# A change to a kernel

A Trainium2 kernel in raw Bass. Each change is traced through the code before it is run; then its result is given, and at the end why.

## The inputs

From the reference program:

~~~python
D_MODEL = 1024
BATCH = 1
SEQ = 512
DEPTH = 1
CHUNK = 64
Q_BLOCK = 128
HEAD_DIM = 64
N_HEADS_SB = 8
N_HEADS_FOX = 8
D_SB = N_HEADS_SB * HEAD_DIM
D_FOX = N_HEADS_FOX * HEAD_DIM
N_BRANCH = 2
IN_SIZES = (D_SB, D_SB, D_SB, D_SB,
            D_FOX, D_FOX, D_FOX, D_FOX,
            N_HEADS_FOX,
            N_BRANCH * D_MODEL)
D_IN = sum(IN_SIZES)
EPS = 1e-6
NEG_BIG = -1e30
N_MEM = 256
MIX_WIDTH = D_MODEL
DA_WIDTH = MIX_WIDTH // 2
CV_WIDTH = MIX_WIDTH - DA_WIDTH
DA_HEADS = 4
DA_VDIM = DA_WIDTH // DA_HEADS
DA_QKDIM = DA_VDIM // 2
ROT_DIM = DA_QKDIM // 4
ROPE_THETA = 500000.0
CV_KERNEL = 31
X_HEADS = 4
X_HEAD_DIM = D_MODEL // X_HEADS
D_FF = 2816
FFN_KERNEL = 3
Q_COLS = DA_HEADS * 2 * DA_QKDIM
K_COLS = DA_HEADS * 2 * DA_QKDIM
V_COLS = DA_HEADS * DA_VDIM
CV_COLS = 2 * CV_WIDTH
IN_COLS = Q_COLS + K_COLS + V_COLS + CV_COLS
_drawn_inputs = setup_inputs
def setup_inputs(seed=0):
    out = dict(first_inputs(seed))
    for name, value in second_inputs(seed + 1).items():
        if name != "x":
            out[name + "_2"] = value
    return out
def setup_inputs(seed=0):
    import zlib
    import numpy as np
    out = dict(_drawn_inputs(seed))
    spreads = {}
    factors = {'norm_g': 5.564,
     'b_gate': 8.0,
     'norm_mix_g_2': 3.1,
     'lam_q1_2': 8.0,
     'lam_k1_2': 2.839,
     'subln_g_2': 5.929,
     'cv_dw_b_2': 3.525,
     'cv_ln_g_2': 6.006,
     'cv_ln_b_2': 6.723,
     'norm_cross_g_2': 8.0,
     'norm_mem_g_2': 8.0,
     'norm_ffn_g_2': 3.988,
     'norm_final_g_2': 2.855}
    for name, (base, spread) in spreads.items():
        noise = np.random.default_rng([zlib.crc32(name.encode()), seed]).standard_normal(out[name].shape)
        drawn = base * np.exp(spread * noise) if base else spread * noise
        out[name] = __import__('jax').numpy.asarray(drawn.astype(out[name].dtype))
    for name, factor in factors.items():
        out[name] = (out[name] * factor).astype(out[name].dtype)
    return out
~~~

## The kernel

This version passes the check below. Parts that the changes do not touch are left out, as marked.

~~~python
from contextlib import ExitStack
import numpy as np
import concourse.bass as bass
from concourse import mybir
F32 = mybir.dt.float32
F32R = mybir.dt.float32r
BF16 = mybir.dt.bfloat16
I32 = mybir.dt.int32
ALU = mybir.AluOpType
ACT = mybir.ActivationFunctionType
AX_X = mybir.AxisListType.X
P = 128
T = 512
D = 1024
KC = 8
M = 256
EPS = 1e-6
NEG = -1e30
LAM_INIT = 0.2
U = 1024
# ... lines 21 to 30 left out
CONSTS = ["ident", "tri8", "m8", "o1024", "o128", "o512", "rot", "triu", "one"]
NCON = len(CONSTS) * 128 + 16
def constants():
    i = np.arange(128)
    c = {
        "ident": np.eye(128),
        "tri8": np.where(i[:, None] >= i[None, :], -8.0, 0.0),
        "m8": np.full((128, 128), -8.0),
        "o1024": np.full((128, 128), 2.0 ** -10),
        "o128": np.full((128, 128), 2.0 ** -7),
        "o512": np.full((128, 128), 2.0 ** -9),
        "triu": np.where(i[:, None] <= i[None, :], 1.0, 0.0),
        "one": np.ones((128, 128)),
    }
    rot = np.zeros((128, 128))
# ... lines 46 to 50 left out
    out = np.zeros((128, NCON), np.float32)
    for n, name in enumerate(CONSTS):
# ... lines 53 to 59 left out
    inv = np.power(np.float32(500000.0), -(np.arange(0, 16, 2, dtype=np.float32) / np.float32(16)))
# ... lines 61 to 65 left out
def masks():
    k = np.arange(128) % 64
    i = np.arange(128)
    out = np.zeros((128, 1024), np.float32)
    for g in range(2):
        row = (k + 64 * g)[:, None]
        out[:, g * 128:g * 128 + 128] = row == i[None, :]
        out[:, 256 + g * 128:384 + g * 128] = np.where(row >= i[None, :], NEG, 0.0)
        out[:, 512 + g * 128:640 + g * 128] = np.where(i[None, :] > row, NEG, 0.0)
    return out
class Queue:
    def __init__(self, name):
        self.name, self.n, self.items, self.seen, self.sem = name, 0, [], {}, None
    def __call__(self, f, *waits, sig=True):
        self.wait(*waits)
        self.items.append((f, self if sig else None, 1))
# ... lines 82 to 84 left out
    def wait(self, *waits):
        for w in waits:
# ... lines 87 to 92 left out
            if self.seen.get(src.name, 0) < n:
                self.seen[src.name] = n
                self.items.append((None, src, n))
    def dma(self, line, f, *waits):
        self.wait(*waits)
        line.n += 16
        self.items.append((f, line, 16))
        return (line, line.n)
# ... lines 101 to 108 left out
class Line:
    def __init__(self, name):
        self.name, self.n, self.sem = name, 0, None
class Temps:
    def __init__(self, tiles):
        self.tiles, self.i, self.last, self.held = tiles, 0, [None] * len(tiles), set()
    def take(self):
        k = self.i % len(self.tiles)
        self.i += 1
        assert k not in self.held
        self.held.add(k)
        return k, self.tiles[k], self.last[k]
    def give(self, k, *tokens):
        self.last[k] = list(tokens)
        self.held.discard(k)
def build(nc, args, order=None):
    names = []
    plan_only = order is None
# ... lines 127 to 133 stand in the diff
        if plan_only:
            return None
        nb = int(np.prod(shape[1:])) * (2 if dt == BF16 else 4)
        if offset is None:
            offset = off[0]
            off[0] += (nb + 31) // 32 * 32
        assert offset + nb <= 229344, (name, offset + nb)
        return nc.alloc_sbuf_tensor_at(name, list(shape), dt, offset=offset)
    with st:
# ... lines 143 to 145 left out
        HH = at("hh", [P, KC, T], F32R)
        HL = at("hl", [P, KC, T], F32R)
        n_tmp = 7
        TM = [at(f"tm{i}", [P, T], F32) for i in range(n_tmp)]
        con_raw = at("con_raw", [P, NCON], F32)
# ... lines 151 to 153 left out
        sm = at("sm", [P, 96], F32)
# ... lines 155 to 161 left out
        X = at("x", [P, KC, T], F32)
# ... lines 163 to 180 left out
        Kl = [at(f"kl{i}", [P, T], F32R) for i in range(2)]
# ... lines 182 to 184 left out
        FT = at("ft", [104, T], F32R)
        MA = at("ma", [P, U], F32, a1)
# ... lines 187 to 189 left out
        CT = at("ct", [P, T], F32)
        STb = at("stb", [P, T], F32)
        cp0 = off[0]
        CP = at("cp", [P, 4, T + 30], F32)
        ac0 = off[0]
        AC = at("ac", [P, 4, T], F32)
# ... lines 196 to 203 left out
        YF = at("yf", [P, 4, T], F32)
# ... lines 205 to 215 left out
        Oh = at("oh", [P, KC, T], F32R)
        Ol = at("ol", [P, KC, T], F32R)
        MTh = at("mth", [P, KC, M], F32R)
        MTl = at("mtl", [P, KC, M], F32R)
# ... lines 220 to 223 left out
        MRB = at("mrb", [P, M], F32)
        CPh = at("cph", [P, 2, T], F32R)
        CPl = at("cpl", [P, 2, T], F32R)
        MEMT = at("memt", [P, KC, M], F32, ymem)
        off[0] = b2
        NZ = 10
        ZH = at("zh", [P, NZ, T], F32R)
        ZL = at("zl", [P, NZ, T], F32R)
        CB = [at(f"cb{i}", [P, T + 2], F32) for i in range(4)]
        if not plan_only:
# ... lines 234 to 243 stand in the diff
        def con_r(name):
            o = CONSTS.index(name) * 128
            return conr[:, o:o + 128]
        CO = len(CONSTS) * 128
        def pcol(name, j=0, rows=P):
            return par_sb[0:rows, POFF[name] + j:POFF[name] + j + 1]
        def a_fn(o, i, func, *w, scale=1.0, bias=None, accum=None):
            def f(e):
                k = {} if accum is None else {"accum_out": accum()}
                k["scale"] = scale() if callable(scale) else scale
                if bias is not None:
                    k["bias"] = bias() if callable(bias) else bias
                return e.activation(o(), i(), func, **k)
            return act(f, *w)
        def tt(q, o, a, b, op, *w):
            return q(lambda e: e.tensor_tensor(o(), a(), b(), op), *w)
        def stt(o, a, s, b, op0, op1, *w):
            return dve(lambda e: e.scalar_tensor_tensor(
                o(), a(), s() if callable(s) else s, b(), op0, op1), *w)
        def ts(q, o, a, s1, s2, op0, op1, *w):
            def f(e):
                x1 = s1() if callable(s1) else s1
                x2 = s2() if callable(s2) else s2
                if op1 is None:
                    return e.tensor_scalar(o(), a(), x1, None, op0)
                return e.tensor_scalar(o(), a(), x1, x2, op0, op1)
            return q(f, *w)
        def cp(q, o, i, *w):
            return q(lambda e: e.tensor_copy(o(), i()), *w)
        def as32(f):
            return lambda: f().bitcast(F32)
        def split_ps(h, l, src, *w, scale=None):
            if scale is None:
                a = a_fn(h, src, ACT.Copy, *w)
                b = tt(dve, l, src, as32(h), ALU.subtract, a, *w)
            else:
                a = a_fn(h, src, ACT.Copy, *w, scale=scale)
                b = stt(l, src, scale, as32(h), ALU.mult, ALU.subtract, a, *w)
            return a, b
        def split_sb(h, l, src, *w, lo=None):
            a = cp(dve, h, src, *w)
            b = tt(lo or dve, l, src, as32(h), ALU.subtract, a, *w)
            return a, b
        state = {"dma": 0, "split": 0, "use": 0}
# ... lines 288 to 291 left out
        def send(j):
            s = j % raw_n
            raw_tok[j] = sp.dma(l_raw[s], lambda e, s=s, j=j: e.dma_start(RAW[s][:, :], units[j]),
# ... lines 295 to 298 left out
        def pump(j):
            read.add(j)
            while state["dma"] < len(order) and state["dma"] - raw_n in read:
                send(state["dma"])
                state["dma"] += 1
        def ahead():
            while state["split"] < len(order):
# ... lines 306 to 313 left out
                if j >= state["dma"]:
# ... lines 315 to 319 left out
                b = pool(lambda e, s=s, r=r: e.tensor_tensor(WL[s][:, :], RAW[r][:, :],
                                                             WH[s][:, :].bitcast(F32), ALU.subtract),
# ... lines 322 to 324 left out
                split_users.append(j)
                state["split"] += 1
                pump(j)
        def use(name):
            if plan_only:
                names.append(name)
# ... lines 331 to 338 left out
        def used(j, tok):
            spl_free[j] = tok
            if not plan_only:
                ahead()
        def use_raw(name):
            if plan_only:
# ... lines 345 to 364 left out
        class Chunk:
            def __init__(self, name, b, rh, rl, n=T, nk=KC, rtok=None, ks=None):
                self.a = (name, b, rh, rl, n, nk, rtok, ks or tuple(range(nk)))
            def half(self, part):
                name, b, rh, rl, n, nk, rtok, order_k = self.a
                if part == 0:
                    self.u = use(name)
                    s, ta, tb, j = self.u
                    pe.wait(bank[b])
                s, ta, tb, j = self.u
                ks = order_k[:nk // 2] if part == 0 else order_k[nk // 2:]
                tok = None
                for k in ks:
                    lh = lambda k=k, s=s: WH[s][:, k * 128:(k + 1) * 128]
                    ll = lambda k=k, s=s: WL[s][:, k * 128:(k + 1) * 128]
                    rt = rtok(k) if rtok else (None, None)
                    o = lambda b=b, n=n: PS[b][:, 0:n]
                    mm(o, lh, lambda k=k: rh(k), k == order_k[0], False, ta, rt[0])
                    mm(o, lh, lambda k=k: rl(k), False, False, rt[1])
                    tok = mm(o, ll, lambda k=k: rh(k), False, k == order_k[-1], tb, sig=k == order_k[-1])
                if part == 1:
                    used(j, tok)
                    self.tok = tok
                return tok
            def both(self):
                self.half(0)
                return self.half(1)
# ... lines 392 to 394 left out
        def hproj(name, b, **kw):
            return Chunk(name, b, *h_r, rtok=lambda k: h_tok[k], **kw)
        if not plan_only:
            t_par = sp.dma(l_par, lambda e: e.dma_start(par_sb[:, :], par))
# ... lines 399 to 401 left out
            t_con = sp.dma(l_con, lambda e: e.dma_start(con_raw[:, :], con))
# ... lines 403 to 405 left out
        else:
            t_con = t_par = None
            t_x = [None, None]
        t_conr = cp(dve, lambda: conr[:, :], lambda: con_raw[:, :], t_con)
        tmps = Temps(TM)
# ... lines 411 to 430 left out
        def square(src, *w, n=T, scale=1.0, q=None):
# ... lines 432 to 443 left out
            def add(b, ones, first, last):
                out_ = lambda: PS[b][:, 0:n]
# ... lines 446 to 489 left out
        def mod_step(part, k, tok):
            r, tr, j = use_raw(("ada", part, k))
            if k == 0:
                tok = ts(dve, lambda: MA[:, :], lambda: RAW[r][:, :], lambda: pcol("c", k), None,
                         ALU.mult, None, tr, t_par, tok)
            else:
                tok = stt(lambda: MA[:, :], lambda: RAW[r][:, :], lambda: pcol("c", k),
                          lambda: MA[:, :], ALU.mult, ALU.add, tr, tok)
            used_raw(j, tok)
            return tok
# ... lines 500 to 511 left out
        tok = None
# ... lines 513 to 515 left out
        tok = m
# ... lines 517 to 605 left out
        def qk_a(h):
            c, r, p = h // 2, 64 * (h % 2), (h // 2) % 2
            later = []
            for i in (3, 2, 1, 0):
# ... lines 610 to 627 left out
                x4 = ts(dve, s2, o, 0.125, 0.0, ALU.mult, ALU.max, m, w2)
                x1 = stt(s1, s2, -16.0, o, ALU.mult, ALU.add, x4, w1)
                x2 = a_fn(s1, s1, ACT.Exp, x1, scale=0.125)
                bank[b] = [x1, x4]
                later.append((i, n, o2, s1, s2, x2, x4, k1, k2))
            for i, n, o2, s1, s2, x2, x4, k1, k2 in later:
                x3 = a_fn(s1, s1, ACT.Ln, x2, bias=1.0)
                x5 = tt(dve, s2, s2, s1, ALU.add, x3, x4)
# ... lines 636 to 641 left out
        def mid_a(h):
            for i in (3, 2, 1, 0):
# ... lines 644 to 652 left out
                k1, t1, w1 = tmps.take()
# ... lines 654 to 679 left out
        def f_steps():
            fc = Chunk(("f", 0), 1, *h_r, rtok=lambda k: h_tok[k])
            def fin():
                m = fc.half(1)
                k1, t1, w1 = tmps.take()
# ... lines 685 to 687 left out
                x0 = ts(dve, s2, lambda: PS[1][0:8, :], lambda: pcol("b_forget", 0, 8), None, ALU.add, None,
                        m, w2, t_par)
                bank[1] = [x0]
                x1 = a_fn(s1, s2, ACT.Abs, x0, w1)
                x2 = a_fn(s1, s1, ACT.Exp, x1, scale=-1.0)
                x3 = a_fn(s1, s1, ACT.Ln, x2, bias=1.0)
                x4 = ts(dve, s2, s2, 0.0, None, ALU.min, None, x1)
                x5 = tt(dve, s2, s2, s1, ALU.subtract, x3, x4)
# ... lines 696 to 698 left out
                x6 = cp(dve, lambda: t1[:, 0:32], lambda: PS[1][:, 0:32], m, x5)
                bank[1] = [x6]
                for n in range(4):
                    for b in range(n + 1):
                        m = mm(lambda n=n: PS[1][0:8, 128 * n:128 * n + 128], lambda b=b: t1[:, 8 * b:8 * b + 8],
                               lambda b=b, n=n: con_f("triu" if b == n else "one"), b == 0, b == n, x6, sig=True)
                x7 = ts(dve, s2, lambda: PS[1][0:8, :], -8.0, None, ALU.mult, None, m)
                x8 = cp(dve, lambda: FT[0:8, :], s2, x7, t_fz)
                x9 = tt(dve, s1, s2, lambda: FT[0:8, :].bitcast(F32), ALU.subtract, x8, m)
                x10 = cp(dve, lambda: FT[32:40, :], s1, x9)
                cp(dve, lambda: FT[64:72, :], lambda: FT[0:8, :].bitcast(F32), x8)
                x10 = cp(dve, lambda: FT[96:104, :], lambda: FT[32:40, :].bitcast(F32), x10)
                tmps.give(k1, x10)
                tmps.give(k2, x9)
                bank[1] = [x7]
                f_tok[0] = x10
            return [lambda: fc.half(0), fin]
# ... lines 716 to 736 left out
        def softmax_tile(b, n, scale, t, w, tw):
# ... lines 738 to 741 left out
            x1 = dve(lambda e: e.tensor_reduce(col(cm)(), PS[b][:, 0:n], AX_X, ALU.max, negate=True), w, tw)
            x2 = ts(dve, col(cb), col(cm), scale, None, ALU.mult, None, x1)
            x3 = a_fn(lambda: t[:, 0:n], lambda: PS[b][:, 0:n], ACT.Exp, x2, tw, scale=scale, bias=col(cb),
                      accum=col(cs))
            return x3, (col(cs), col(cr))
        softmax_tile.n = 0
        def softmax_sum(x3, cols):
            cs, cr = cols
            return dve(lambda e: e.reciprocal(cr(), cs()), x3), cr
        pt_tok, pt2 = {}, {}
        def turn(b, nj, t, dh, dl, ready, wfree):
            for j in range(nj):
                m = pe(lambda e, j=j: e.transpose(PS[b][:, 128 * j:128 * j + 128], t[:, 128 * j:128 * j + 128],
                                                  con_f("ident")), ready, t_con, bank[b])
# ... lines 756 to 759 left out
        def sel(h):
            r = 64 * (h % 2)
            return conr[r:r + 40, CO + h:CO + h + 1].to_broadcast([40, 128])
        def qk_b(h):
            c, r, p = h // 2, 64 * (h % 2), (h // 2) % 2
            later = []
            for i in range(4):
# ... lines 767 to 774 left out
                k1, t1, w1 = tmps.take()
                x3, cols = softmax_tile(b, n, 0.125, t1, m, w1)
                later.append((i, n, k1, t1, x3, cols))
            for i, n, k1, t1, x3, cols in later:
                x4, rc = softmax_sum(x3, cols)
                x5 = ts(dve, lambda t1=t1, n=n: t1[:, 0:n], lambda t1=t1, n=n: t1[:, 0:n], rc, None, ALU.mult,
                        None, x4)
                pt_tok[i] = (k1, t1, x3, x5)
            q_free[p] = m
        def mid_b(h):
            for i in range(4):
                k1, t1, x3, x5 = pt_tok[i]
                m, a, l = turn(2 + i, i + 1, t1, lambda i=i: PTh[:, 0:i + 1, 128 * i:128 * i + 128],
                               lambda i=i: PTl[:, 0:i + 1, 128 * i:128 * i + 128], [x5, x3], pt_free[0])
                tmps.give(k1, m)
                pt2[i] = (a, l)
        def pv_b(h):
# ... lines 792 to 795 left out
                lh = lambda j=j: VBh[:, j, c * 128:(c + 1) * 128]
                ll = lambda j=j: VBl[:, j, c * 128:(c + 1) * 128]
                w = [[list(pt2[i]) for i in range(4)], list(vb[j]), bank[b]]
                m = mm3(o, lh, ll, lambda j=j: PTh[:, j, 128 * j:T], lambda j=j: PTl[:, j, 128 * j:T],
                        j == 0, j == 3, wh=w, sig=j == 3)
            pt_free[0] = m
# ... lines 802 to 807 stand in the diff
            c = h // 2
# ... lines 809 to 814 stand in the diff
                    run(steps, max(0, len(steps) - 2))
                qk_b(h + 1)
            m = pv_b(h)
            t = gate_y(h, m, VAh, VAl, pv_done)
# ... lines 819 to 825 stand in the diff
        if not plan_only:
            t_xr = sp.dma(l_x2, lambda e: e.dma_start(X[:, :, :], xin), pv_done)
        def half_unit(name, b0, rh, rl, rtok, n=T):
            s, ta, tb, j = use(name)
            toks = []
            for g in range(2):
                pe.wait(bank[b0 + g])
                for k in range(4):
                    lh = lambda k=k, g=g, s=s: WH[s][:, k * 256 + g * 128:k * 256 + g * 128 + 128]
                    ll = lambda k=k, g=g, s=s: WL[s][:, k * 256 + g * 128:k * 256 + g * 128 + 128]
                    o = lambda g=g: PS[b0 + g][:, :]
                    tok = mm3(o, lh, ll, lambda k=k: rh(k), lambda k=k: rl(k), k == 0, k == 3,
                              wh=[ta, rtok(k)[0]], wl=[tb, rtok(k)[1]], sig=k == 3)
                toks.append(tok)
# ... lines 840 to 846 left out
        for u in range(4):
            ta = half_unit(("oa", u), 0, lambda k: YAh[:, k, :], lambda k: YAl[:, k, :], lambda k: ya_tok[k])
            tb = half_unit(("ob", u), 2, lambda k: VAh[:, k, :], lambda k: VAl[:, k, :], lambda k: yb_tok[k])
            for g in range(2):
                f = 2 * u + g
                ms = []
                for x in range(2):
                    b = 4 + 2 * g + x
                    tok = hproj(("g", 8 * x + f), b).both()
                    h_read[0] = tok
                    k1, t1, w1 = tmps.take()
                    sg = a_fn(lambda t1=t1: t1[:, :], lambda b=b: PS[b][:, :], ACT.Sigmoid, tok, w1, t_par,
                              bias=lambda x=x, f=f: pcol("b_gate", 8 * x + f))
                    bank[b] = [sg]
                    yb_, ty = (g, ta[g]) if x == 0 else (2 + g, tb[g])
                    pr = tt(dve, lambda t1=t1: t1[:, :], lambda t1=t1: t1[:, :], lambda yb_=yb_: PS[yb_][:, :],
                            ALU.mult, sg, ty)
                    bank[yb_] = [pr]
                    ms.append((k1, t1, pr))
                (k1, t1, p1), (k2, t2, p2) = ms
                s_ = tt(dve, lambda t1=t1: t1[:, :], lambda t1=t1: t1[:, :], lambda t2=t2: t2[:, :], ALU.add,
# ... lines 868 to 870 left out
                tmps.give(k1, hi, lo)
                tmps.give(k2, s_)
                mg_tok[f] = (hi, lo)
        x_rd = [None] * KC
        x_tok = [None] * KC
        def residual(f, b, tok, gname, gate=None, wx=None, both=False):
            if gate is None:
                x = tt(dve, lambda: X[:, f, :], lambda: PS[b][:, :], lambda: X[:, f, :], ALU.add, tok, wx,
                       x_rd[f])
            else:
                x = stt(lambda: X[:, f, :], lambda: PS[b][:, :], gate, lambda: X[:, f, :], ALU.mult, ALU.add,
                        tok, wx)
            bank[b] = [x]
            if gname:
                g = (lambda: sm[:, 40 + f:41 + f]) if both else (lambda: pcol(gname, f))
                hi = a_fn(lambda: HH[:, f, :], lambda: X[:, f, :], ACT.Copy, x, h_read[0], scale=g)
                lo = stt(lambda: HL[:, f, :], lambda: X[:, f, :], g, lambda: HH[:, f, :].bitcast(F32),
                         ALU.mult, ALU.subtract, hi)
                h_tok[f] = (hi, lo)
            sq, add = square(lambda: X[:, f, :], x)
            x_rd[f] = [sq, hi] if gname else [sq]
            x_tok[f] = x
            if both:
                sq2, add2 = square(lambda: X[:, f, :], x, scale=lambda: pcol("final_g", f))
                x_rd[f].append(sq2)
                def adds(b_, ones, first, last):
                    add(b_, ones, first, last)
                    return add2(6, ones, first, last)
                return adds
# ... lines 900 to 909 stand in the diff
                               both=both)
# ... lines 911 to 958 stand in the diff
        x2_, c2_ = root_cols(6, st_tok, raw=True)
        rc2 = lambda: sm[:, 64:68]
        x2 = tt(dve, rc2, c1_, c1_, ALU.mult, x1)
        x2 = tt(dve, rc2, rc2, c2_, ALU.mult, x2, x2_)
        x3 = a_fn(rc2, rc2, ACT.Sqrt, x2, bias=eps)
        x3 = dve(lambda e: e.reciprocal(rc2(), rc2()), x3)
        t_rc = tt(dve, rc2, rc2, c1_, ALU.mult, x3)
        m = spread(7, rc2, t_rc)
        t_rb = cp(dve, rb, lambda: PS[7][:, :], m)
        bank[7] = [t_rb]
        m = spread(6, c1_, x1)
        t_r1 = cp(dve, r1, lambda: PS[6][:, :], m)
        bank[6] = [t_r1]
        for f in range(KC):
            xf = lambda f=f: X[:, f, :]
            x_new = stt(xf, xf, lambda f=f: pcol("final_g", f), r1, ALU.mult, ALU.mult, t_r1, x_rd[f])
        free1 = st_tok
        t_c2 = tt(dve, lambda: CT[:, :], lambda: CT[:, :], rb, ALU.mult, x11, t_rb)
        t_s2 = tt(dve, lambda: STb[:, :], lambda: STb[:, :], rb, ALU.mult, x8, t_rb)
        t_pad = pool(lambda e: e.memset(CP[:, :, 0:30], 0.0), free1)
# ... lines 979 to 989 stand in the diff
            xc = a_fn(lambda t2=t2: t2[:, :], lambda t2=t2: t2[:, :], ACT.Sigmoid, xb)
            xd = tt(dve, lambda j=j: CP[:, j, 30:30 + T], lambda t1=t1: t1[:, :], lambda t2=t2: t2[:, :],
                    ALU.mult, xa, xc, free1)
            tmps.give(k1, xd)
            tmps.give(k2, xd)
            cp_tok[j] = xd
# ... lines 996 to 999 left out
        def tap(j, x):
            w = lambda: pcol("cv_dw_w_2", 4 * x + j)
            o = lambda: AC[:, j, :]
            i = lambda: CP[:, j, x:x + T]
            if x == 0:
                conv_last[j] = ts(dve, o, i, w, lambda: pcol("cv_dw_b_2", j), ALU.mult, ALU.add, cp_tok[j], t_pad,
                                  free1, t_par)
            else:
                if j < 2:
                    conv_last[j] = stt(o, i, w, o, ALU.mult, ALU.add, conv_last[j])
                else:
                    v = cv_n[0] % 2
                    cv_n[0] += 1
                    a = a_fn(lambda: CV[v][:, :], i, ACT.Copy, cv_free_[v], cp_tok[j], t_pad, scale=w)
                    conv_last[j] = tt(pool, o, o, lambda: CV[v][:, :], ALU.add, a, conv_last[j])
                    cv_free_[v] = conv_last[j]
        for j0 in (0, 1):
            for x in range(31):
                for j in (j0, j0 + 2):
                    conv_steps.append(lambda j=j, x=x: tap(j, x))
        v2 = vproj("dv", V2h, V2l, free1, scale=lambda t: (lambda: sm[:, 64 + t:65 + t]), stok=t_rc)
# ... lines 1021 to 1024 left out
        def d_steps(h):
            p = h % 2
            out_ = []
            for b, nm, dh, dl, dt in ((0, "dq", DQh, DQl, dq_tok), (1, "dk", DKh, DKl, dk_tok)):
                ch = Chunk((nm, h), b, *h_r, rtok=lambda k: h_tok[k])
                def second(b=b, ch=ch, dh=dh, dl=dl, dt=dt):
                    m = ch.half(1)
# ... lines 1032 to 1034 left out
                    k1, t1, w1 = tmps.take()
                    x1 = tt(dve, lambda: t1[:, :], ps, lambda: CT[:, :], ALU.mult, m, w1, t_c2)
                    mm(ps, lambda: con_r("rot"), lambda: RTh[:, :], True, False, hi, lo, x1, t_conr)
                    m2 = mm(ps, lambda: con_r("rot"), lambda: RTl[:, :], False, True, lo, sig=True)
                    rt_free[0] = m2
                    k2, t2, w2 = tmps.take()
                    x2 = tt(dve, lambda: t2[:, :], ps, lambda: STb[:, :], ALU.mult, m2, w2, t_s2)
                    bank[b] = [x2]
                    x3 = tt(dve, lambda: t2[:, :], lambda: t2[:, :], lambda: t1[:, :], ALU.add, x2, x1)
                    dt[h] = split_sb(lambda: dh[p][:, :], lambda: dl[p][:, :], lambda: t2[:, :], x3, dq_free[p])
                    tmps.give(k1, x3)
                    tmps.give(k2, dt[h][1])
                out_ += [lambda ch=ch: ch.half(0), second]
            return out_
# ... lines 1049 to 1051 left out
        def qk_d(n_):
            h, i = n_ // 4, n_ % 4
            p, n = h % 2, 128 * (i + 1)
            got = []
            for c in range(2):
# ... lines 1057 to 1064 left out
                k1, t1, w1 = tmps.take()
                x3, cols = softmax_tile(b, n, 0.125, t1, m, w1)
                got.append((k1, t1, x3, cols))
                bank[b] = [x3]
                run(conv_steps, 2)
            at_tok[n_] = got
            if i == 3:
                dq_free[p] = m
        def join_d(n_):
# ... lines 1074 to 1079 left out
            x5 = a_fn(n1, n1, ACT.Copy, e1, r1, scale=c1)
            x6 = ts(dve, c2, c2, lambda: sm[:, 24:25], None, ALU.mult, None, r2, t_nl)
            x7 = stt(n2, n2, c2, n1, ALU.mult, ALU.add, x6, x5, e2)
            tmps.give(k1, x7)
            at_tok[n_] = (k2, t2, x7)
        def turn_d(n_):
            i = n_ % 4
            k2, t2, x7 = at_tok[n_]
            o = 128 * (i % 2)
            m, a, l = turn(6, i + 1, t2, lambda: ATh[:, 0:i + 1, o:o + 128], lambda: ATl[:, 0:i + 1, o:o + 128],
                           [x7], at_free[0])
            tmps.give(k2, m)
            at_tok[n_] = (a, l)
        def pv_d(s):
            h, half = s // 2, s % 2
            b = 7
            js = 2 * half + 2
            for j in range(js):
                o0 = max(0, 128 * j - 256 * half)
# ... lines 1099 to 1104 left out
            x = a_fn(lambda: YF[:, h, 256 * half:256 * half + 256], lambda: PS[b][:, 0:256], ACT.Copy, m, x_new, t_rb)
# ... lines 1106 to 1118 left out
        def ln_diff(j):
            ln[j] = tt(dve, lambda: AC[:, j, :], lambda: PS[0][:, :], lambda: AC[:, j, :], ALU.subtract, ln["m"])
# ... lines 1121 to 1126 left out
        def ln_out(j):
            k1, t1, w1 = late_t.take()
            s1 = lambda: t1[:, :]
            x1 = stt(s1, lambda: AC[:, j, :], -1.0, lambda: PS[1][:, :], ALU.mult, ALU.mult, ln["s"], ln[j], w1)
            x2 = a_fn(s1, s1, ACT.Silu, x1, t_par, scale=lambda: pcol("cv_ln_g_2", j),
                      bias=lambda: pcol("cv_ln_b_2", j))
            yc_tok[j] = split_sb(lambda: YCh[:, j, :], lambda: YCl[:, j, :], s1, x2, [conv_last[x] for x in range(4)],
                                 lo=pool)
            bank[1] = [x1]
            late_t.give(k1, *yc_tok[j])
# ... lines 1137 to 1143 left out
        def sub_out(h, b):
            r_, c_ = sub[h]
            m = spread(b, c_, r_)
            k1, t1, w1 = late_t.take()
            s1 = lambda: t1[:, :]
            x1 = stt(s1, lambda: YF[:, h, :], lambda: sm[:, 25:26], lambda: PS[b][:, :], ALU.mult, ALU.mult, m,
                     t_sg, w1)
            bank[b] = [x1]
            yd_tok[h] = split_sb(lambda: YDh[:, h, :], lambda: YDl[:, h, :], s1, x1, dq_free[0], lo=pool)
            late_t.give(k1, *yd_tok[h])
# ... lines 1154 to 1164 left out
        late = {10: [lambda: sub_sum(0, 0), lambda: sub_sum(1, 1), lambda: sub_out(0, 0), lambda: sub_out(1, 1)],
# ... lines 1166 to 1168 left out
                14: [lambda: sub_sum(2, 0), lambda: wo2[0].half(0), lambda: sub_out(2, 0), lambda: wo2[1].half(0)],
                15: [lambda: wo2[2].half(0), lambda: wo2[3].half(0)]}
# ... lines 1171 to 1191 left out
                sq_free[1] = [sq_free[1], *cv_free_]
            if n == 15:
                m = pv_d(7)
        h_read[0] = dq_last[0]
        sub_late = [lambda: sub_sum(3, 0), lambda: sub_out(3, 0)]
        att_done = m
        for f in sub_late:
# ... lines 1199 to 1204 stand in the diff
        t_mem = None
        if not plan_only:
            t_mem = sp.dma(l_mem, lambda e: e.dma_start(MEMT[:, :, :], memin), free2)
        for k in range(KC):
            _, add = square(lambda k=k: MEMT[:, k, :], t_mem, n=M)
            s_ = add(6, "o1024", k == 0, k == KC - 1)
        a, r_ = root(lambda: MRB[:, :], 6, s_, n=M)
        m_tok = [None] * KC
        for k in range(KC):
            k1, t1, w1 = tmps.take()
            s1 = lambda t1=t1: t1[:, 0:M]
            x1 = stt(s1, lambda k=k: MEMT[:, k, :], lambda k=k: pcol("norm_mem_g_2", k), lambda: MRB[:, :],
                     ALU.mult, ALU.mult, r_, w1)
            m_tok[k] = split_sb(lambda k=k: MTh[:, k, :], lambda k=k: MTl[:, k, :], s1, x1, free2)
            tmps.give(k1, m_tok[k][1])
        mem_read = x1
# ... lines 1221 to 1224 left out
        def c_steps(h):
            p = h % 2
            out_ = []
            for g in range(2):
                f = 2 * h + g
                ch = Chunk(("ck", f), g, *m_r, rtok=lambda k: m_tok[k], n=M)
                def fin(f=f, g=g, ch=ch):
                    m = ch.half(1)
# ... lines 1233 to 1235 left out
                out_ += [lambda ch=ch: ch.half(0), fin]
            def vals():
                for u in range(2):
                    s, ta, tb, j = use(("cv", h, u))
                    for mt in range(2):
# ... lines 1241 to 1249 left out
                            mm(o, lh, rh, k == 0, False, ta, list(m_tok[k]))
                            mm(o, lh, rl, False, False, tb)
                            tok = mm(o, ll, rh, False, k == 7, sig=kk == 3)
                        if u == 1:
                            cv_tok[h, mt] = split_ps(lambda mt=mt: CVh[p][:, mt, :], lambda mt=mt: CVl[p][:, mt, :],
                                                     lambda mt=mt: PS[mt][:, 0:256], tok, cv_free[p])
# ... lines 1256 to 1273 stand in the diff
        def qk_c(h):
            p = h % 2
            later = []
            for i in range(4):
                b = 2 + i
                for g in range(2):
# ... lines 1280 to 1284 left out
                k1, t1, w1 = tmps.take()
                x3, cols = softmax_tile(b, M, 1.0 / 16, t1, m, w1)
                bank[b] = [x3]
                later.append((i, k1, t1, x3, cols))
            for i, k1, t1, x3, cols in later:
                x4, rc = softmax_sum(x3, cols)
                x5 = ts(dve, lambda t1=t1: t1[:, 0:M], lambda t1=t1: t1[:, 0:M], rc, None, ALU.mult, None, x4, x3)
                ct_tok[i] = (k1, t1, x5)
            ck_free[p] = m
            qk_c.last = m
        def mid_c(h):
            for i in range(4):
                k1, t1, x5 = ct_tok[i]
                m, a, l = turn(2 + i, 2, t1, lambda i=i: CPh[:, :, 128 * i:128 * i + 128],
                               lambda i=i: CPl[:, :, 128 * i:128 * i + 128], [x5], cp_free[0])
                tmps.give(k1, m)
# ... lines 1301 to 1325 left out
            mid_c(h)
            run(steps, 3)
            if h < 3:
                run(steps, 99)
                qk_c(h + 1)
            pv_c(h, q_done)
# ... lines 1332 to 1337 stand in the diff
        cb_n = [0]
# ... lines 1339 to 1345 stand in the diff
            bank[b] = [x1]
            k1, t1, w1 = tmps.take()
            s1 = lambda: t1[:, :]
            x2 = a_fn(s1, lambda: CB[q][:, 2:2 + T], ACT.Copy, x1, w1, scale=lambda: pcol("ffn_dw_w_2", 88 + f))
            x3 = stt(s1, lambda: CB[q][:, 1:1 + T], lambda: pcol("ffn_dw_w_2", 44 + f), s1, ALU.mult, ALU.add, x2,
                     cb_tok[q])
            x4 = stt(s1, lambda: CB[q][:, 0:T], lambda: pcol("ffn_dw_w_2", f), s1, ALU.mult, ALU.add, x3)
            cb_free[q] = x4
            return k1, t1, x4
        def up(n):
            s = n % NZ
            k1, t1, x1 = conv3(n, 2 * (n % 2))
            g = a_fn(lambda: t1[:, :], lambda: t1[:, :], ACT.Silu, x1)
            k2, t2, x2 = conv3(22 + n, 2 * (n % 2) + 1)
            z = tt(dve, lambda: t2[:, :], lambda: t2[:, :], lambda: t1[:, :], ALU.mult, g, x2)
            z_tok[n] = split_sb(lambda: ZH[:, s, :], lambda: ZL[:, s, :], lambda: t2[:, :], z, z_free.get(s), free3,
                                lo=pool)
            tmps.give(k1, z)
            tmps.give(k2, *z_tok[n])
        def down(g, last):
            add = None
            nk = min(8, 22 - 8 * g)
            for f in range(KC):
                b = 4 + f % 2
                zz = [(8 * g + k) % NZ for k in range(nk)]
                tok = Chunk(("down", g, f), b, lambda k: ZH[:, zz[k], :], lambda k: ZL[:, zz[k], :], nk=nk,
                            rtok=lambda k: z_tok[8 * g + k]).both()
# ... lines 1373 to 1376 left out
                else:
                    xf = lambda f=f: X[:, f, :]
                    x = tt(dve, xf, lambda b=b: PS[b][:, :], xf, ALU.add, tok, x_rd[f])
# ... lines 1380 to 1384 left out
        for n in range(9):
            up(n)
        down(0, False)
        for n in range(9, 17):
            up(n)
        down(1, False)
        for n in range(17, 22):
            up(n)
        st_tok = down(2, True)
        a, t_rb = root(rb, 7, st_tok)
        for f in range(KC):
            x = stt(lambda f=f: X[:, f, :], lambda f=f: X[:, f, :], lambda f=f: pcol("norm_final_g_2", f), rb,
                    ALU.mult, ALU.mult, t_rb, x_rd[f])
            if not plan_only:
                t_out = sp.dma(l_out, lambda e, f=f: e.dma_start(out[f * 128:(f + 1) * 128, :], X[:, f, :]), x)
        if plan_only:
            return names
        sp.wait(t_out)
        assert state["use"] == len(order) and state["dma"] == len(order), state
        for q in (pe, act, dve, pool, sp):
            q.sem = st.enter_context(nc.semaphore("s_" + q.name))
        for l in lines:
            l.sem = st.enter_context(nc.semaphore(l.name))
        with nc.Block() as block:
# ... lines 1409 to 1412 left out
            block.sync(lambda e: sp.emit(e))
    return names
def pack_units(order, w):
    def cols(a, c0, n=128, k0=0, nk=8):
        blk = a[128 * k0:128 * (k0 + nk), c0:c0 + n]
        if blk.shape[1] < n:
            blk = np.concatenate([blk, np.zeros((blk.shape[0], n - blk.shape[1]), blk.dtype)], axis=1)
        return blk.reshape(nk, 128, n).transpose(1, 0, 2).reshape(128, nk * n)
    win, wada, wsb, wfox, wout = w["w_in"][0], w["w_ada"][0], w["w_o_sb"][0], w["w_o_fox"][0], w["w_out"][0]
    win2, wout2, wcq, wckv, wco = w["w_in_2"][0], w["w_out_2"][0], w["w_cq_2"][0], w["w_ckv_2"][0], w["w_co_2"][0]
    wup, wdown = w["w_up_2"][0], w["w_down_2"][0]
    res = np.zeros((len(order), 128, U), np.float32)
    for n, u in enumerate(order):
# ... lines 1426 to 1451 left out
        elif k == "cq":
# ... lines 1453 to 1459 left out
        elif k == "up":
# ... lines 1461 to 1465 left out
def pack_params(w):
    res = np.zeros((128, NPAR), np.float32)
    for name, n in PARAMS:
        a = np.asarray(w[name])
        o = POFF[name]
        if name == "b_forget":
            res[0:8, o] = a.reshape(8)
        elif name == "cv_dw_w_2":
            res[:, o:o + n] = a.reshape(31, 4, 128).transpose(2, 0, 1).reshape(128, n)
        elif name == "ffn_dw_w_2":
            res[:, o:o + n] = a.reshape(3, 44, 128).transpose(2, 0, 1).reshape(128, n)
        else:
            res[:, o:o + n] = a.reshape(n, 128).T
    return res
def kernel(**inputs):
    import concourse.bacc as bacc
    from concourse.bass_utils import run_bass_kernel_spmd
    w = {k: np.asarray(v) for k, v in inputs.items()}
# ... lines 1484 to 1489 stand in the diff
        "xin": np.ascontiguousarray(w["x"][0].T.reshape(KC, 128, T).transpose(1, 0, 2)),
        "memin": np.ascontiguousarray(w["mem_2"][0].T.reshape(KC, 128, M).transpose(1, 0, 2)),
        "posin": np.ascontiguousarray(np.broadcast_to(w["positions_2"][0], (128, T))),
        "lamin": np.ascontiguousarray(np.broadcast_to(np.concatenate(
            [w[n][0] for n in ("lam_q1_2", "lam_k1_2", "lam_q2_2", "lam_k2_2")]), (128, 256))),
    }
    nc = bacc.Bacc("TRN2", target_bir_lowering=False, num_devices=1)
    args = [nc.dram_tensor(n, a.shape, mybir.dt.from_np(a.dtype), kind="ExternalInput").ap()
            for n, a in arrays.items()]
    args.append(nc.dram_tensor("out", (D, T), F32, kind="ExternalOutput").ap())
    build(nc, args, order)
    r = run_bass_kernel_spmd(nc, [arrays], core_ids=[0])
    return np.ascontiguousarray(r.results[0]["out"].T).reshape(1, T, D)
~~~

## The check

Each version is built for the chip and then run in the instruction-level simulator with its race detector on. The run must end, and the outputs must be finite and agree with the reference within bounds. A version can fail by a data race, a semaphore race, a deadlock, NaN or inf, wrong values, a read of memory that it has not written, or a refusal by the build. The simulator fills memory that was never written with NaN and refuses most reads of bytes that still belong to an earlier tile.

## Change 1, to the kernel above

~~~diff
--- before.py
+++ after.py
@@ -127,7 +127,7 @@
     raw_n = 4
     spl_n = 4
     if not plan_only:
-        units, par, con, msk, xin, memin, posin, lamin, out = args
+        units, gate_w, par, con, msk, xin, memin, posin, lamin, out = args
     st = ExitStack()
     off = [16512]
     def at(name, shape, dt, offset=None):
@@ -234,10 +234,10 @@
             PS = [nc.alloc_psum_tensor(f"ps{i}", [P, T], F32) for i in range(8)]
         pe, act, dve, pool, sp = (Queue(n) for n in ("pe", "act", "dve", "pool", "sp"))
         l_raw = [Line(f"l_raw{i}") for i in range(raw_n)]
-        l_mk0, l_mk1, l_x, l_xb, l_x2, l_mem, l_con, l_par, l_pos, l_lam, l_out = (
-            Line(n) for n in ("l_mk0", "l_mk1", "l_x", "l_xb", "l_x2", "l_mem", "l_con", "l_par", "l_pos", "l_lam", "l_out"))
+        l_mk0, l_mk1, l_x, l_xb, l_x2, l_g0, l_g1, l_mem, l_con, l_par, l_pos, l_lam, l_out = (
+            Line(n) for n in ("l_mk0", "l_mk1", "l_x", "l_xb", "l_x2", "l_g0", "l_g1", "l_mem", "l_con", "l_par", "l_pos", "l_lam", "l_out"))
         l_msk = [l_mk0, l_mk1]
-        lines = l_raw + l_msk + [l_x, l_xb, l_x2, l_mem, l_con, l_par, l_pos, l_lam, l_out]
+        lines = l_raw + l_msk + [l_x, l_xb, l_x2, l_g0, l_g1, l_mem, l_con, l_par, l_pos, l_lam, l_out]
         def con_f(name, w=128):
             o = CONSTS.index(name) * 128
             return con_raw[:, o:o + w]
@@ -802,6 +802,25 @@
             return m
         yb_tok = {}
         gate_tok = pv_done
+        def gate_load(k, tok):
+            got = []
+            for x, line in enumerate((l_g0, l_g1)):
+                k1, t1, w1 = tmps.take()
+                tr = None
+                if not plan_only:
+                    tr = sp.dma(line, lambda e, t1=t1, x=x: e.dma_start(t1[:, :], gate_w[k, :, T * x:T * x + T]), w1, tok)
+                got.append((k1, t1, tr))
+            return got
+        def gate_add(k, got, tok):
+            for x, (k1, t1, tr) in enumerate(got):
+                o = lambda x=x: MA[:, T * x:T * x + T]
+                i = lambda t1=t1: t1[:, :]
+                if k == 0:
+                    tok = ts(dve, o, i, lambda: pcol("c", k), None, ALU.mult, None, tr, tok)
+                else:
+                    tok = stt(o, i, lambda: pcol("c", k), o, ALU.mult, ALU.add, tr, tok)
+                tmps.give(k1, tok)
+            return tok
         qk_b(0)
         steps = []
         for h in range(8):
@@ -809,6 +828,7 @@
             if h % 2 == 0:
                 steps += q_steps("b", c + 1) if c < 3 else []
             mid_b(h)
+            got = gate_load(h, gate_tok)
             run(steps, 1)
             if h < 7:
                 if h % 2 == 1:
@@ -819,7 +839,7 @@
             if t:
                 yb_tok[c] = t
             run(steps, 2 if h % 2 == 0 else 9)
-            gate_tok = mod_step(2, h, gate_tok)
+            gate_tok = gate_add(h, got, gate_tok)
         pv_done = m
         t_gate, _ = mod_end(2, gate_tok, 0)
         t_xr = None
@@ -900,10 +920,12 @@
             return add
         def out_chunks(name, rh, rl, rtok, banks, ks=None):
             return [Chunk((name, f), banks[f % len(banks)], rh, rl, rtok=rtok, ks=ks) for f in range(KC)]
-        def out_proj(chunks, gname, gate=None, wx=None, both=False, lead=0):
+        def out_proj(chunks, gname, gate=None, wx=None, both=False, lead=0, hook=None):
             add = None
             for f in range(KC):
                 tok = chunks[f].half(1) if f < lead else chunks[f].both()
+                if hook and f == 3:
+                    hook()
                 if add:
                     add(7, "o1024", f == 1, False)
                 add = residual(f, chunks[f].a[1], tok, gname, gate=(lambda f=f: gate(f)) if gate else None, wx=wx,
@@ -911,48 +933,53 @@
             warm(ACT.Sqrt)
             return add(7, "o1024", False, True)
         mg_read = (pe, pe.n)
-        kp, tp, wp = tmps.take()
-        ka, tag, wa = tmps.take()
-        kk_, tk, wk = tmps.take()
-        kl, tl, wl_ = tmps.take()
-        if plan_only:
-            t_pos = t_lam = None
-        else:
-            t_pos = sp.dma(l_pos, lambda e: e.dma_start(tp[:, :].bitcast(I32), posin), wp)
-            t_lam = sp.dma(l_lam, lambda e: e.dma_start(tl[:, 0:256], lamin), wl_)
-        C1 = 6.28125
-        C2 = float(np.float32(np.round((2 * np.pi - C1) * 2 ** 20) / 2 ** 20))
-        C3 = float(2 * np.pi - C1 - C2)
-        MAGIC = 12582912.0
-        ang, kr, pv_ = lambda: tag[:, :], lambda: tk[:, :], lambda: tp[:, :]
-        x0 = cp(dve, ang, lambda: tp[:, :].bitcast(I32), t_pos, wa)
-        x1 = ts(dve, ang, ang, lambda: con_raw[:, CO + 8:CO + 9], None, ALU.mult, None, x0, t_con)
-        x2 = ts(dve, kr, ang, float(1 / (2 * np.pi)), MAGIC, ALU.mult, ALU.add, x1, wk)
-        x3 = ts(dve, kr, kr, MAGIC, None, ALU.subtract, None, x2)
-        x4 = stt(ang, kr, -C1, ang, ALU.mult, ALU.add, x3)
-        x5 = stt(ang, kr, -C2, ang, ALU.mult, ALU.add, x4)
-        x6 = stt(ang, kr, -C3, ang, ALU.mult, ALU.add, x5)
-        x7 = ts(dve, ang, ang, -3.1415925, 3.1415925, ALU.max, ALU.min, x6)
-        x8 = a_fn(lambda: STb[:, :], ang, ACT.Sin, x7, mg_read)
-        x9 = a_fn(kr, ang, ACT.Abs, x7)
-        x10 = ts(dve, kr, kr, -1.0, float(np.pi / 2), ALU.mult, ALU.add, x9)
-        x11 = a_fn(lambda: CT[:, :], kr, ACT.Sin, x10, mg_read)
-        tmps.give(kp, x0)
-        tmps.give(ka, x8, x9)
-        tmps.give(kk_, x11)
-        x0 = tt(dve, lambda: tl[:, 256:320], lambda: tl[:, 0:64], lambda: tl[:, 64:128], ALU.mult, t_lam)
-        x1 = tt(dve, lambda: tl[:, 320:384], lambda: tl[:, 128:192], lambda: tl[:, 192:256], ALU.mult, t_lam)
-        x2 = dve(lambda e: e.tensor_reduce(sm[:, 26:28], tl[:, 256:384].rearrange("p (a b) -> p a b", a=2), AX_X,
-                                           ALU.add), x0, x1)
-        x3 = a_fn(lambda: sm[:, 28:30], lambda: sm[:, 26:28], ACT.Exp, x2)
-        x4 = tt(dve, lambda: sm[:, 30:31], lambda: sm[:, 29:30], lambda: sm[:, 28:29], ALU.subtract, x3)
-        t_nl = ts(dve, lambda: sm[:, 24:25], lambda: sm[:, 30:31], -LAM_INIT, None, ALU.add, None, x4)
-        t_sg = ts(dve, lambda: sm[:, 25:26], lambda: pcol("subln_g_2"), 1.0 - LAM_INIT, None, ALU.mult, None, t_par)
-        tmps.give(kl, x2)
+        tabs = {}
+        def tables():
+            kp, tp, wp = tmps.take()
+            ka, tag, wa = tmps.take()
+            kk_, tk, wk = tmps.take()
+            kl, tl, wl_ = tmps.take()
+            if plan_only:
+                t_pos = t_lam = None
+            else:
+                t_pos = sp.dma(l_pos, lambda e: e.dma_start(tp[:, :].bitcast(I32), posin), wp)
+                t_lam = sp.dma(l_lam, lambda e: e.dma_start(tl[:, 0:256], lamin), wl_)
+            C1 = 6.28125
+            C2 = float(np.float32(np.round((2 * np.pi - C1) * 2 ** 20) / 2 ** 20))
+            C3 = float(2 * np.pi - C1 - C2)
+            MAGIC = 12582912.0
+            ang, kr, pv_ = lambda: tag[:, :], lambda: tk[:, :], lambda: tp[:, :]
+            x0 = cp(dve, ang, lambda: tp[:, :].bitcast(I32), t_pos, wa)
+            x1 = ts(dve, ang, ang, lambda: con_raw[:, CO + 8:CO + 9], None, ALU.mult, None, x0, t_con)
+            x2 = ts(dve, kr, ang, float(1 / (2 * np.pi)), MAGIC, ALU.mult, ALU.add, x1, wk)
+            x3 = ts(dve, kr, kr, MAGIC, None, ALU.subtract, None, x2)
+            x4 = stt(ang, kr, -C1, ang, ALU.mult, ALU.add, x3)
+            x5 = stt(ang, kr, -C2, ang, ALU.mult, ALU.add, x4)
+            x6 = stt(ang, kr, -C3, ang, ALU.mult, ALU.add, x5)
+            x7 = ts(dve, ang, ang, -3.1415925, 3.1415925, ALU.max, ALU.min, x6)
+            x8_ = x8 = a_fn(lambda: STb[:, :], ang, ACT.Sin, x7, mg_read)
+            x9 = a_fn(kr, ang, ACT.Abs, x7)
+            x10 = ts(dve, kr, kr, -1.0, float(np.pi / 2), ALU.mult, ALU.add, x9)
+            x11 = a_fn(lambda: CT[:, :], kr, ACT.Sin, x10, mg_read)
+            tmps.give(kp, x0)
+            tmps.give(ka, x8, x9)
+            tmps.give(kk_, x11)
+            x0 = tt(dve, lambda: tl[:, 256:320], lambda: tl[:, 0:64], lambda: tl[:, 64:128], ALU.mult, t_lam)
+            x1 = tt(dve, lambda: tl[:, 320:384], lambda: tl[:, 128:192], lambda: tl[:, 192:256], ALU.mult, t_lam)
+            x2 = dve(lambda e: e.tensor_reduce(sm[:, 26:28], tl[:, 256:384].rearrange("p (a b) -> p a b", a=2), AX_X,
+                                               ALU.add), x0, x1)
+            x3 = a_fn(lambda: sm[:, 28:30], lambda: sm[:, 26:28], ACT.Exp, x2)
+            x4 = tt(dve, lambda: sm[:, 30:31], lambda: sm[:, 29:30], lambda: sm[:, 28:29], ALU.subtract, x3)
+            t_nl = ts(dve, lambda: sm[:, 24:25], lambda: sm[:, 30:31], -LAM_INIT, None, ALU.add, None, x4)
+            t_sg = ts(dve, lambda: sm[:, 25:26], lambda: pcol("subln_g_2"), 1.0 - LAM_INIT, None, ALU.mult, None, t_par)
+            tmps.give(kl, x2)
+            tabs["t"] = (x8_, x11, t_nl, t_sg)
         t_fm = tt(dve, lambda: sm[:, 40:48], lambda: par_sb[:, POFF["final_g"]:POFF["final_g"] + 8],
                   lambda: par_sb[:, POFF["norm_mix_g_2"]:POFF["norm_mix_g_2"] + 8], ALU.mult, t_par)
         st_tok = out_proj(out_chunks("wo", mgh, mgl, lambda k: mg_tok[k], (0, 1, 2)), "norm_mix_g_2",
-                          gate=lambda f: sm[:, 16 + f:17 + f], wx=[t_xr, t_gate, t_fm], both=True)
+                          gate=lambda f: sm[:, 16 + f:17 + f], wx=[t_xr, t_gate, t_fm], both=True, hook=tables)
+        x8, x11, t_nl, t_sg = tabs["t"]
+        pre = [hproj(("u", 0), 0).both(), hproj(("u", 4), 1).both()]
         rb = lambda: RB[:, :]
         r1 = lambda: YF[:, 0, :]
         x1, c1_ = root_cols(7, st_tok)
@@ -979,11 +1006,11 @@
         cp_tok = {}
         for j in range(4):
             b0, b1 = ((0, 1), (2, 3), (4, 5), (0, 1))[j]
-            ua = hproj(("u", j), b0).both()
+            ua = pre[0] if j == 0 else hproj(("u", j), b0).both()
             k1, t1, w1 = tmps.take()
             xa = tt(dve, lambda t1=t1: t1[:, :], lambda b0=b0: PS[b0][:, :], rb, ALU.mult, ua, w1, t_rb)
             bank[b0] = [xa]
-            ub = hproj(("u", 4 + j), b1).both()
+            ub = pre[1] if j == 0 else hproj(("u", 4 + j), b1).both()
             k2, t2, w2 = tmps.take()
             xb = tt(dve, lambda t2=t2: t2[:, :], lambda b1=b1: PS[b1][:, :], rb, ALU.mult, ub, w2, t_rb)
             bank[b1] = [xb]
@@ -1199,6 +1226,7 @@
             f()
         scr[0] = tmps
         st_tok = out_proj(wo2, "norm_cross_g_2", lead=4)
+        cq_pre = {f: hproj(("cq", f), b).both() for f, b in ((0, 0), (1, 1))}
         a, t_rb = root(rb, 7, st_tok)
         free2 = st_tok
         mem_tok = {}
@@ -1256,18 +1284,20 @@
                             bank[mt] = list(cv_tok[h, mt])
                     used(j, tok)
             out_.append(vals)
+            q_out = []
             for g in range(2):
                 f = 2 * h + g
-                ch = hproj(("cq", f), g)
+                ch = None if f in cq_pre else hproj(("cq", f), g)
                 def fin(f=f, g=g, ch=ch):
-                    m = ch.half(1)
+                    m = ch.half(1) if ch else cq_pre[f]
                     k1, t1, w1 = tmps.take()
                     x = tt(dve, lambda: t1[:, :], lambda: PS[g][:, :], rb, ALU.mult, m, t_rb, w1)
                     bank[g] = [x]
                     cq_tok[f] = split_sb(lambda: Oh[:, f, :], lambda: Ol[:, f, :], lambda: t1[:, :], x, free2,
                                          mem_read)
                     tmps.give(k1, cq_tok[f][1])
-                out_ += [lambda ch=ch: ch.half(0), fin]
+                q_out += ([lambda ch=ch: ch.half(0)] if ch else []) + [fin]
+            out_ = out_ + q_out if h else q_out + out_
             return out_
         cp_free = [free2]
         ct_tok, ct2 = {}, {}
@@ -1332,6 +1362,7 @@
         h_read[0] = (pe, pe.n)
         st_tok = out_proj(out_chunks("co", lambda k: Oh[:, k, :], lambda k: Ol[:, k, :], lambda k: o_tok[k], (0, 1, 2)),
                           "norm_ffn_g_2")
+        up_pre = {f: hproj(("up", f), b).both() for f, b in ((0, 0), (22, 1), (1, 2), (23, 3))}
         a, t_rb = root(rb, 7, st_tok)
         free3 = st_tok
         cb_tok = [pool(lambda e, i=i: e.memset(CB[i][:, 0:2], 0.0), free3) for i in range(4)]
@@ -1339,7 +1370,7 @@
         cb_free = [None] * 4
         z_tok, z_free = {}, {}
         def conv3(f, b):
-            tok = hproj(("up", f), b).both()
+            tok = up_pre.pop(f) if f in up_pre else hproj(("up", f), b).both()
             q = cb_n[0] % 4
             cb_n[0] += 1
             x1 = tt(dve, lambda: CB[q][:, 2:2 + T], lambda: PS[b][:, :], rb, ALU.mult, tok, t_rb, cb_free[q], free3)
@@ -1484,6 +1515,7 @@
     order = build(None, None)
     arrays = {
         "units": pack_units(order, w),
+        "gate_w": np.ascontiguousarray(w["w_ada"][0][:, 2048:3072].reshape(KC, 128, 1024)),
         "par": pack_params(w),
         "con": constants(),
         "msk": masks(),
~~~

### Trace

1. Hunks in order.
- `args` gains `gate_w` after `units`. Lines `l_g0`, `l_g1` are added and listed in `lines`: two more semaphores.
- `gate_load`/`gate_add` replace `mod_step(2, h, ...)`. They touch two `TM` slots per head, both halves of `MA`, and two DMAs on SP.
- `out_proj` gains `hook`, called at f == 3. The table code becomes `tables()` (four `TM` slots, `CT`, `STb`, `sm` 24 to 30).
- `pre` issues chunks ("u",0) on bank 0 and ("u",4) on bank 1 before the statistics are finished.
- `cq_pre` issues ("cq",0) and ("cq",1) on banks 0 and 1. `c_steps(0)` puts its q steps first.
- `up_pre` issues ups 0, 22, 1, 23 on banks 0 to 3; `conv3` pops them.
- `arrays` gains `gate_w`, shape (8, 128, 1024).

2. Do host and builder names agree? The dict order is units, gate_w, par, and the unpacking is `units, gate_w, par, ...`, so they match. `gate_w[k, :, T*x:T*x+T]` is [128, 512] fp32 into `t1[:, :]` of [P, T] F32, 2 KiB per partition. Row 128k+p lies on partition p, as `res[:, o:o + n] = a.reshape(n, 128).T` places `c`. Columns 2048:3072 are the third block of 1024. The packing of "ada" is left out, but "part 2" of width U = 1024 is consistent with it.

3. DMA semaphores: can two transfers share a line in flight? For k=0 both DMAs wait on `pv_done`; l_g0 and l_g1 go to 16. `gate_add(0)` makes x=0 wait l_g0 ≥ 16 and x=1 wait l_g1 ≥ 16 plus the x=0 token, and returns the x=1 token. The k=1 DMAs wait on that token, so both old transfers have been consumed before 32 can start to fill. A middle trip k=4 goes from 64 to 80 after the k=3 token, and k=7 ends at 128 the same way. The Trainium skill warns that two in-flight DMAs on one semaphore can meet a wait early. Here there is one in flight per line, so that cannot occur.

4. Data in the slots: the DMA into `t1` waits `w1`, the slot's last users. After `mid_b`, `tmps.give(k1, m)` is the PE transpose token, and the transposes themselves waited on `[x5, x3]`. The DVE reads of `t1` wait `tr`. `tmps.give(k1, tok)` hands over the DVE token that read it. Writes and reads are ordered.

5. `MA`: trip k=0 writes halves 0:512 and 512:1024 after `pv_done`, the same starting token that `mod_step` received. Trips 1 to 7 read and write each half after the previous token. Every DVE write chains through `tok`, so the final `gate_tok` given to `mod_end` covers both halves. `t_par` is no longer named in the k=0 operation; does `pcol("c", k)` race the load? `mod_step` with k == 0 names `t_par` on the same DVE queue, and `Queue.wait` records it in `seen`. An earlier DVE instruction has therefore already waited, and the engine's queue is FIFO. Closed, as far as parts 0 and 1 use `mod_step` in the left-out lines.

6. Can the SP waits deadlock? The new `sp.dma` waits name tokens already emitted: slot users, `pv_done`, the previous `gate_add`. Weight sends for consumers issued earlier are ahead of it on SP. Every wait points to something emitted earlier, so no cycle forms; the cost is only delay.

7. Slot assertion: `assert k not in self.held`, seven slots in rotation. After `mid_b(h)` nothing from `qk_b(h)` is held. `gate_load` takes a and a+1 and keeps them until `gate_add`. `qk_b(h+1)` takes four, a+2 to a+5 if no step took one before. One slot, a+6, remains for `gate_y` and the run steps; a second take would reach held slot a. Do `gate_y` and `q_steps` together take more than one per trip? Their bodies are left out, so this cannot be settled from print. A query projection going straight through `split_ps` needs none, and one product tile in `gate_y` would fit exactly.

8. At the last trip h=7 there is no `qk_b(8)`, so there is more room. At trip h=0 the takes of `qk_b(0)` are given in `mid_b(0)` first.

9. `hook` at f=3: `chunks[3].both()` is issued, then `tables()` runs, then `add` for f=2. Up to two squares of f=2 (`both=True`) may hold slots if they hold one each; with four more that is six of seven. The table slots are given inside the hook. The pending `add` comes next, before the f=3 residual takes more. Room exists on that reading; the body of `square` is left out.

10. Table contents: `STb` and `CT` writes still wait `mg_read`, taken before `out_proj`, and they now run later than before. `x8_` saves the Sin token before other names are reused, and `tabs["t"]` returns `(x8_, x11, t_nl, t_sg)`. These are assigned before `t_c2` (waits x11) and `t_s2` (waits x8). `t_fm` does not use the moved names. The `sm` columns 24 to 30 do not meet 40 to 47 or 16 to 23, which the residuals read.

11. `pre`: after `out_proj`, f=6 used bank 0 and f=7 bank 1 (banks (0,1,2)), with `bank[b] = [x]` set by `residual`. `pe.wait(bank[b])` therefore orders the first matmul after both DVE reads. The rhs waits `h_tok[k]`, all eight set by then. Do the intervening operations touch banks 0 and 1? Printed ones use `spread(7, ...)` and `spread(6, ...)` and read PS[7], PS[6]; `root_cols` is called with 7 and 6. At j=0, b0, b1 = 0, 1 match `pre[0]` and `pre[1]`. At j=3 banks 0 and 1 are reused after `bank[b0] = [xa]`. HH is overwritten only behind `h_read[0] = dq_last[0]`, whose PE token is later than `pre`.

12. `cq_pre`: `hproj` waits banks 0 and 1, last recorded by `ln_out` (`bank[1] = [x1]`) and `sub_out(3, 0)` (`bank[0] = [x1]`). Next printed users are banks 7 and 6. The danger is that "ck" for h=0 also targets banks g = 0, 1, which would overwrite the unread cq result. `out_ + q_out if h else q_out + out_` puts both `fin` steps first at h=0. They read PS[0] and PS[1] and set `bank[g] = [x]`; then ck's `half(0)` waits on it. For h=1 f is 2, 3, not in `cq_pre`, and the old order stays. `Oh` writes still wait `free2, mem_read`, so MEMT readers are safe. `vals` follows ck as before.

13. MEMT's DMA waits `free2 = st_tok`, which precedes `cq_pre`. `cq_pre` reads only HH, HL, WH, WL and PSUM, none of them the `b2`/`ymem` tiles, so no new reader is uncovered.

14. `up_pre`: banks 0, 1, 2, 3 equal 2*(n%2) and 2*(n%2)+1 for n=0 and 1. `bank[3]` carries its earlier reader. `up(0)` pops 0 and 22, `up(1)` pops 1 and 23, `up(2)` issues normally on bank 0 after `bank[b] = [x1]`. The statistics use bank 7. `order` comes from the plan pass through the same calls, so unit data follows the new sequence.

15. The riskiest new access is the early cq result held in banks 0 and 1, closed by `q_out + out_`. The gate DMA into recycled slots is closed by `w1, tok`. The only open point is the seven-slot assertion with unseen helpers. No printed line produces a fault, so the forecast is a pass with that build refusal as the remaining risk.

Verdict before the run: it passes the check (chance of passing: 80 in 100).

### Result

The version passed the check.

## Why change 1 passed

A near version failed with a semaphore race:

~~~text
SemaphoreRace: SP (I-13077) increments semaphore 114:l_g0 from 16 to 32 and is not ordered after DVE (I-9629)'s wait for it >= 16, which can be met by SP (I-13070) (incremented it to 16) and also by this update: on hardware the wait may pass after either.
~~~

From that version to this one:

~~~diff
--- before.py
+++ after.py
@@ -803,5 +803,5 @@
         yb_tok = {}
         gate_tok = pv_done
-        def gate_load(k):
+        def gate_load(k, tok):
             got = []
             for x, line in enumerate((l_g0, l_g1)):
@@ -809,5 +809,5 @@
                 tr = None
                 if not plan_only:
-                    tr = sp.dma(line, lambda e, t1=t1, x=x: e.dma_start(t1[:, :], gate_w[k, :, T * x:T * x + T]), w1)
+                    tr = sp.dma(line, lambda e, t1=t1, x=x: e.dma_start(t1[:, :], gate_w[k, :, T * x:T * x + T]), w1, tok)
                 got.append((k1, t1, tr))
             return got
@@ -829,5 +829,5 @@
                 steps += q_steps("b", c + 1) if c < 3 else []
             mid_b(h)
-            got = gate_load(h)
+            got = gate_load(h, gate_tok)
             run(steps, 1)
             if h < 7:
~~~

The place where this change could most easily have broken is the reuse of one DMA semaphore for eight transfers. `gate_load` runs once per head, and each call increments `l_g0` and `l_g1` by 16. The `h=0` increment is consumed by the DVE operation in `gate_add` that waits on `tr`, that is `l_g0` ≥ 16.

In the near version the DMA waited only on `w1`, the last use of its temporary slot. That token comes from another user of the slot; it does not say that DVE has passed its wait on `l_g0`. The message shows this: SP (I-13077) raises `l_g0` from 16 to 32 and is not ordered after DVE (I-9629)'s wait for ≥ 16.

In this version the call is `gate_load(h, gate_tok)` and the DMA ends in `w1, tok`. For `k ≥ 1`, `tok` is the DVE token returned by the previous `gate_add`. Its second operation waits on the first, so both line waits are past before either line rises again.

The rule behind the message: an increment that could also satisfy an earlier wait must be ordered after that wait or after the increments that the wait counted. The Trainium skill gives the chip's reason: with two DMAs in flight on one semaphore, early engine completions of the second can fill the first's count.

The trace in hindsight. The forecast was right. Step 3 decided it: it ran `l_g0` through 16, 32, 64 to 80 and 128, and closed the reuse with the previous `gate_add` token, the very wait that the near version lacked. The pass settles step 7's open doubt: `assert k not in self.held` did not fire with two slots held per head. It also settles the smaller doubt in step 9 about four table slots inside the hook. Steps 2, 5, 7, 9, 11 and 12 rested partly on left-out lines: the "ada" packing, the earlier `mod_step` calls, the bodies of `gate_y` and the query steps, `square`, the setting of `dq_last`, and the banks of `wo2`, whose residuals also set `bank[b]` just before `cq_pre`.

To carry over. When a change reuses one DMA semaphore for a transfer per loop trip and each trip's count is waited for, check that each new DMA waits on a token of the instruction that waited for the previous count or of a later one on that engine, or on the previous count itself. The slot's own last-use token need not give that order.
